# A change to a kernel

A Trainium2 kernel in raw Bass. Each change is traced through the code before it is run; then its result is given, and at the end why.

## The inputs

From the reference program:

~~~python
D_MODEL = 1024
BATCH = 1
SEQ = 1024
DEPTH = 1
HEAD_DIM = 64
D_MIX = D_MODEL
D_ATTN = D_MIX // 2
D_SGU = D_MIX - D_ATTN
N_ATTN_HEADS = D_ATTN // HEAD_DIM
N_SGU_GROUPS = D_SGU // HEAD_DIM
SGU_GROUP_DIM = D_SGU // N_SGU_GROUPS
D_IN_PROJ = 3 * D_ATTN + 2 * D_SGU
DILATED_BRANCHES = ((128, 1), (512, 4), (2048, 16))
SGU_CHUNK = 128
D_FF = 4 * D_MODEL
N_REL_BUCKETS = 32
REL_MAX_DISTANCE = 1024
RMS_EPS = 1e-6
LN_EPS = 1e-5
NEG_INF = -1e30
N_HEADS = 8
N_KV_HEADS = 2
ATTN_WIDTH = N_HEADS * HEAD_DIM
CONV_CH = D_MODEL - ATTN_WIDTH
N_IDX_HEADS = 8
IDX_DIM = 64
TOPK_MAX = 256
CONV_K = 31
D_FF_2 = 4 * D_MODEL
ROPE_THETA = 500000.0
Q_BLOCK = 128
EPS = 1e-6
SPLITS = (ATTN_WIDTH, N_KV_HEADS * HEAD_DIM, N_KV_HEADS * HEAD_DIM,
          N_IDX_HEADS * IDX_DIM, IDX_DIM, N_IDX_HEADS, 2 * CONV_CH)
D_IN = ATTN_WIDTH + 4 * N_KV_HEADS * HEAD_DIM // 2 + N_IDX_HEADS * IDX_DIM + IDX_DIM + N_IDX_HEADS + 2 * CONV_CH
_drawn_inputs = setup_inputs
def setup_inputs(seed=0):
    out = dict(first_inputs(seed))
    for name, value in second_inputs(seed + 1).items():
        if name != "x":
            out[name + "_2"] = value
    return out
def setup_inputs(seed=0):
    import zlib
    import numpy as np
    out = dict(_drawn_inputs(seed))
    spreads = {}
    factors = {'sgu_ln_b': 5.699,
     'b_ada_2': 6.038,
     'g_mix_2': 8.0,
     'conv_b_2': 56.694,
     'conv_norm_g_2': 44.689,
     'conv_norm_b_2': 64.0,
     'g_mlp_2': 8.0,
     'g_final_2': 8.408}
    for name, (base, spread) in spreads.items():
        noise = np.random.default_rng([zlib.crc32(name.encode()), seed]).standard_normal(out[name].shape)
        drawn = base * np.exp(spread * noise) if base else spread * noise
        out[name] = __import__('jax').numpy.asarray(drawn.astype(out[name].dtype))
    for name, factor in factors.items():
        out[name] = (out[name] * factor).astype(out[name].dtype)
    return out
~~~

## The kernel

This version passes the check below. Parts that the changes do not touch are left out, as marked.

~~~python
from contextlib import ExitStack
import numpy as np
import concourse.bass as bass
from concourse import mybir
F32 = mybir.dt.float32
F32R = mybir.dt.float32r
U32 = mybir.dt.uint32
U8 = mybir.dt.uint8
I32 = mybir.dt.int32
ACT = mybir.ActivationFunctionType
ALU = mybir.AluOpType
AX = mybir.AxisListType
P = 128
S = 1024
D = 1024
KT_N = D // P
# ... lines 17 to 40 left out
OUT1 = IN1 + N_IN1
FFN1 = OUT1 + 8
# ... lines 43 to 68 left out
A_XT = A_WLO + 8192
A_XH = A_XT + 32768
A_XL = A_XH + 32768
A_R = A_XL + 32768
N_STRIP = 512
N_TABLE = 2 * S + 2 * N_STRIP
N_SCORE = sum(P * (i + 1) for i in range(TOPK_TILE, NT))
def score_at(i):
    return sum(P * (j + 1) for j in range(TOPK_TILE, i))
# ... lines 78 to 142 left out
    def __init__(self, sem, n=0):
        self.sem, self.n = sem, n
# ... lines 145 to 151 left out
def build(nc, slabs, ada, xT, vecs, lnrow, sgu_wT, rel_bias, positions, consts, hot, outT, dbg=None):
# ... lines 153 to 155 left out
    def sem(name):
        return ctx.enter_context(nc.semaphore(name))
# ... lines 158 to 162 left out
    def small(name, n, dt=F32):
        t = at(name, [P, n], small_at[0], dt)
        small_at[0] += -(-4 * n // 32) * 32
        assert small_at[0] <= A_RAW
# ... lines 167 to 193 left out
    assert A_V + 8 * NT * ATT + 2 * S <= nc.sbuf_usable_end
# ... lines 195 to 211 left out
    ADA = [at(f"ADA{b}", [P, KT_N, P], A_R + 65536 + 4096 * b) for b in range(4)]
    RED = at("RED", [P, 12, P], A_XT + 15872)
# ... lines 214 to 221 left out
    assert A_R + 79872 + 4096 <= nc.sbuf_usable_end and A_WHI + 14336 + 2048 <= A_XT
# ... lines 223 to 243 left out
    assert o <= nc.sbuf_usable_end
# ... lines 245 to 251 left out
    assert A_COS + 12288 + 2 * 4224 <= nc.sbuf_usable_end
# ... lines 253 to 276 left out
    assert o <= A_XH
# ... lines 278 to 297 left out
    silc = small("silc", 8)
# ... lines 299 to 304 left out
    keep = small("keep", NQ, U32)
    mag = small("mag", NQ, U32)
    cand = small("cand", NQ, U32)
    thr = small("thr", NQ)
    above_mag = small("above_mag", NQ)
    eye = small("eye", CB)
    phase_b = small("phase_b", 4 * PHASES)
    raw_loaded = [sem(f"raw_loaded{b}") for b in range(2)]
    hi_ready, lo_ready = sem("hi_ready"), sem("lo_ready")
    slab_done = sem("slab_done")
    psum_free = [sem(f"psum_free{b}") for b in range(2)]
    params_loaded, sgu_loaded = sem("params_loaded"), sem("sgu_loaded")
    tile_loaded = [sem(f"tile_loaded{k}") for k in range(KT_N)]
    hot_loaded, tab_made, tab_stored = sem("hot_loaded"), sem("tab_made"), sem("tab_stored")
    tab_copied = sem("tab_copied")
    bias_loaded = [sem(f"bias_loaded{b}") for b in range(2)]
    x_hi, x_split = sem("x_hi"), sem("x_split")
    turned_in, turned, turn_out = sem("turned_in"), sem("turned"), sem("turn_out")
    sq_ready, sq_used = sem("sq_ready"), sem("sq_used")
    stat_ready, var_ready, root_ready = sem("stat_ready"), sem("var_ready"), sem("root_ready")
    rstd_ready, spread_ready, hf_ready = sem("rstd_ready"), sem("spread_ready"), sem("hf_ready")
    strip_loaded = [sem(f"strip_loaded{b}") for b in range(2)]
    row_loaded = [sem(f"row_loaded{b}") for b in range(2)]
    keys_rounded, queries_rounded, query_pad = sem("keys_rounded"), sem("queries_rounded"), sem("query_pad")
    operands_ready, ones_set = sem("operands_ready"), sem("ones_set")
    zeros_set, lows_ready = sem("zeros_set"), sem("lows_ready")
    values_ready = sem("values_ready")
    guard_scores, guard_taken = sem("guard_scores"), sem("guard_taken")
    row_ready, row_made = sem("row_ready"), sem("row_made")
    st_ready, st_taken, pt_ready, pt_used = sem("st_ready"), sem("st_taken"), sem("pt_ready"), sem("pt_used")
    sums_out = sem("sums_out")
    inverse_ready, att_scaled = sem("inverse_ready"), sem("att_scaled")
    least_scores, least_taken, shift_ready = sem("least_scores"), sem("least_taken"), sem("shift_ready")
    s2_ready, p2_ready, p2_used = sem("s2_ready"), sem("p2_ready"), sem("p2_used")
    sums2_out, inverse2_ready, att2_scaled = sem("sums2_out"), sem("inverse2_ready"), sem("att2_scaled")
    consts_ready, ones2_set = sem("consts_ready"), sem("ones2_set")
    eye_ready, wt_zero, wt_ready, wt_moved = sem("eye_ready"), sem("wt_zero"), sem("wt_ready"), sem("wt_moved")
    phases_ready, band_ready, conv_used, conv_out = sem("phases_ready"), sem("band_ready"), sem("conv_used"), sem("conv_out")
    conv_evicted = sem("conv_evicted")
    masks_made = sem("masks_made")
    first_scaled = sem("first_scaled")
    odd_ready, odd_used, even_ready, even_used = sem("odd_ready"), sem("odd_used"), sem("even_ready"), sem("even_used")
    stack_hi, stack_lo = sem("stack_hi"), sem("stack_lo")
    mixed_ready, mixed_mm, gated = sem("mixed_ready"), sem("mixed_mm"), sem("gated")
    dve_seq, act_seq, pool_seq = sem("dve_seq"), sem("act_seq"), sem("pool_seq")
    xre_loaded = [sem(f"xre_loaded{b}") for b in range(4)]
    xt_ready = sem("xt_ready")
    spilled, x_back = sem("spilled"), sem("x_back")
# ... lines 353 to 359 stand in the diff
    raw_copied = sem("raw_copied")
    ki_doubled, wi_turned, wi_ready = sem("ki_doubled"), sem("wi_turned"), sem("wi_ready")
    idx_scores, idx_relu, idx_added, idx_masked = sem("idx_scores"), sem("idx_relu"), sem("idx_added"), sem("idx_masked")
    v2_turned, v2_ready = sem("v2_turned"), sem("v2_ready")
    cu_raw, sig_ready, glu_ready = sem("cu_raw"), sem("sig_ready"), sem("glu_ready")
    conv_ready, conv_mean, conv_centred = sem("conv_ready"), sem("conv_mean"), sem("conv_centred")
    cand_ready, act_counted = sem("cand_ready"), sem("act_counted")
    unit_done, unit_hi, unit_lo, sums_made = sem("unit_done"), sem("unit_hi"), sem("unit_lo"), sem("sums_made")
    relued, squared, op_hi, op_lo, op_made = sem("relued"), sem("squared"), sem("op_hi"), sem("op_lo"), sem("op_made")
    bank_read, early_loaded = sem("bank_read"), sem("early_loaded")
    cleared, out_stored, mask01 = sem("cleared"), sem("out_stored"), sem("mask01")
    def V(name, k=0):
        c = VCOL[name] + k
        return vec[:, c:c + 1]
    flat = lambda t: t[:, :, :].rearrange("p a b -> p (a b)")
    Gf, TPf = [flat(t) for t in G], [flat(t) for t in TP]
    UNITS2 = [(i, r) for i in range(NT) for r in ((0, 1) if i < NT - 1 else (1, 0))]
    STEPS = [(u, c) for u, (i, r) in enumerate(UNITS2) for c in range(i + 1)]
    last_step = [max(n for n, (v, _) in enumerate(STEPS) if v == u) for u in range(len(UNITS2))]
    MIN_AHEAD = 2
    def least_by(n):
        u, c = STEPS[n]
        ahead, length = u + MIN_AHEAD, UNITS2[u][0] + 1
        return min(4 * ahead + 4 * (c + 1) // length, 4 * len(UNITS2))
    def mask_of(i):
        return MASKS[:, score_at(i):score_at(i + 1)]
    def diagonal(u):
        return (DGM if u < len(UNITS2) - 2 else DGM_LAST)[u % 2]
    def least_out(p):
        i = UNITS2[p // 4][0]
        return TPf[0][:, (p % 2) * HALF:(p % 2) * HALF + (i + 1) * P] if i < 4 else TPf[0][:, 0:(i + 1) * P]
    PE_TILES = 3
    PE_GROUPS = PHASES * PE_TILES
    FIRST_STEP, CONV_STEPS = 3, 54
    PHASES_OF_TILE, OUT_OF_TILE = 16 * PHASES * PHASES, 16 * PHASES * PHASES
    def band_of(n):
        return BAND[n % 3] if n < PHASES else BAND[3 + n % 2]
    def conv_by(n):
        total = BLOCKS * (PE_GROUPS - PHASES)
        return min(max(total * (n + 1 - FIRST_STEP) // CONV_STEPS, 0), total)
    def conv_end(n):
        return FIRST_STEP + CONV_STEPS * (n + 1 - PHASES) / (PE_GROUPS - PHASES)
    dve_taps = [(j, tap) for j in range(PE_TILES, 4) for tap in range(CONV_K)]
    TAPS_OF_UNIT = [0, 0, 0, 1, 1, 2, 1, 2, 2, 3, 2, 4, 4, 5, 4, 0] if dve_taps else [0] * 16
    assert sum(TAPS_OF_UNIT) == len(dve_taps)
    ACT_TILES, DVE_TILES = (1, 2, 5), (0, 3, 4)
    bits_beside = {m: 2 if m <= 10 and m != 5 else 3 for m in range(4, 17)}
    bits_beside[16] = BITS - sum(v for m, v in bits_beside.items() if m < 16)
    def halves(h):
        a, b = slice(0, DH), slice(DH, P)
        return (b, a) if h % 2 else (a, b)
    GUARD_AHEAD = 12
    GUARD_EARLY = 10
    PV_BEHIND = 3
    OPERAND_AT = (0, 1, 3, 4)
    ROUND_AT = 6
    def near_window(t):
        return min(max(P * t - DH, 0), S - 2 * P)
    def near_keys(back, t):
        return back[:, S - P * (t + 1):S - P * t]
    def far_keys(back, tile):
        c, a = divmod(tile, 2)
        first = S - 1 - c - 4 * (P * a + P - 1)
        return back[:, first:first + 4 * P - 3:4]
    by_class = lambda t: t.rearrange("p (u c) -> p c u", c=4)
    def near_queries(q, t):
        u0 = near_window(t) // 4
        return q.rearrange("p (c u) -> p c u", c=4)[:, :, u0:u0 + DH]
    def guard_out(p):
        return G[p % 2] if p < GUARD_EARLY else TP[0]
    def strip(h, d):
        s_ = STRIP[h % 2][:, 0, :] if d < 4 else STRIP[h % 2][:, 1, :]
        if d < 4:
            offs = [near_window(t) - P * t + P for t in (2 * d, 2 * d + 1)]
            dims = [[offs[1] - offs[0], 2], [1, 4], [4, DH]]
        else:
            offs = [P, 0]
            dims = [[-P, 2], [1, 2 * P]]
        return bass.AP(tensor=s_.tensor, offset=s_.offset + offs[0], ap=[list(s_.ap[0])] + dims)
    def taken(g):
        return psum_free[g % 2], g // 2 + 2
    def slabs_of(eng, g0, first, last, body):
        pairs = (last - first) // 2
        if pairs >= 2:
            with eng.Fori(0, pairs) as t:
                for j in range(2):
                    g = g0 + first + j
                    body(t * 2 + (first + j), t * 2 + g, g % 2, t + g // 2)
            first += 2 * pairs
        for m in range(first, last):
# ... lines 450 to 455 stand in the diff
    SQUARES_FROM, STAT_AT, MEANS_AT = len(STEPS) - 8, len(STEPS) - 3, FIRST_STEP + CONV_STEPS + 5
    SPREAD_AT = STAT_AT + 2
    LAST2 = len(UNITS2) - 1
    assert [u for u in range(len(UNITS2)) if last_step[u] + PV_BEHIND >= len(STEPS)] == [LAST2]
    def slab_of(unit):
        return FFN2 + FF_SLAB_AT[unit[:2]]
    def early(unit):
        return unit[0] == PAIR and unit[1] >= LAST_PART + 2 and unit[2] == 0
    def unit_source(unit):
        kind, n, v = unit
        if early(unit):
            return EARLY_RAW[:, n % 2, :]
        block = raw[slab_of(unit) % 2][:, :].rearrange("p (a n) -> p a n", n=UNIT_COLS)
        if kind == UP:
            return block[:, v, :]
        return WSUM[n % 2][:, SUM_OF[v], :] if v in SUM_OF else block[:, RAW_OF[v], :]
    def freed_by(r):
        return UNIT_AT[RING_UNITS[r - RING]] + 1
    PREPARE_AT = {}
    for r in range(FIRST_PREPARED, len(RING_UNITS)):
        step = max(freed_by(k) - 1 for k in range(RING, r + 1)) if r >= RING else -1
        PREPARE_AT.setdefault(step, []).append(r)
    def bank_of(pair, q):
        if q in (3, 5):
            return G[(FFN2 + UP_SLABS - 1) % 2][:, 1, :] if pair == PAIRS - 1 else TP[1][:, 1, :]
        if q == 2:
            return TP[1][:, 0, :]
        return G[(FFN2 + UP_SLABS - 2) % 2][:, pair % 2, :] if pair >= LAST_PART + 2 else TP[0][:, pair % 2, :]
    def tile_done(n):
        return UNIT_AT[(UP, n, 3)]
    def tile_step(n):
        return UNIT_AT[(UP, n + 1, 1)] if n % FF_TILES == 0 and n else tile_done(n)
    TILES_AT = {}
    for n in range(UP_SLABS):
        for stage in range(3):
            TILES_AT.setdefault(tile_step(n) + (stage if n < UP_SLABS - 1 else min(stage, 1)), []).append((n, stage))
    halves_of = lambda t: t.rearrange("p (a n) -> p a n", a=2)
    SQUARED_TILE = [t for p in range(FF_TILES) for t in (p + 4, p)]
    block = ctx.enter_context(nc.Block())
    @block.sync
    def _(sp):
        def load(g, b):
            sp.dma_start(raw[b][:, :], slabs[bass.ds(g, 1), :, :].rearrange("a p n -> p (a n)")
                         if not isinstance(g, int) else slabs[g, :, :]).then_inc(raw_loaded[b], 16)
        for k in range(KT_N):
            sp.dma_start(XT[:, k, :], xT_v[:, k, :]).then_inc(tile_loaded[k], 16)
        sp.dma_start(cst[:, :], consts).then_inc(params_loaded, 16)
        load(0, 0)
        sp.dma_start(vec[:, :], vecs).then_inc(params_loaded, 16)
        load(1, 1)
        first_loop, last_loop = (IN2 + 16 - 2) // 2, (OUT2 + 3 - 1) // 2
        assert IN2 % 2 == 0 and OUT2 % 2 == 1
        def next_slab(g):
            sp.wait_ge(lo_ready, g - 1)
            load(g, g % 2)
        def load_pairs(first, end):
            with sp.Fori(first, end) as t:
                for j in range(2):
                    sp.wait_ge(lo_ready, t * 2 + (1 + j))
                    load(t * 2 + (2 + j), j)
        def to_phases(j):
            sp.wait_ge(glu_ready, j + 1)
            sp.wait_ge(pool_seq, 3)
            sp.wait_ge(roped, 10)
            if j > 1:
                sp.wait_ge(conv_out, OUT_OF_TILE * (j - 1))
            for q in range(PHASES):
                for g in range(PHASES):
                    sp.dma_start(XP[j % 2][CB * q:CB * (q + 1), g, :], CUQ[CB * g:CB * (g + 1), j, q, :]).then_inc(phases_ready, 16)
        def to_channels(j, g):
            sp.wait_ge(conv_evicted, PHASES * j + g + 1)
            if j == 0:
                sp.wait_ge(conv_used, PHASES)
                sp.wait_ge(wt_moved, 1)
            for at_p in range(PHASES):
                p = PHASES - 1 - at_p
                sp.dma_start(YC[CB * g:CB * (g + 1), j, p * S // PHASES:(p + 1) * S // PHASES],
# ... lines 533 to 544 stand in the diff
        for a in range(N_ADA):
            if a % ADA_PER_SLAB == 0:
                next_slab(3 + a // ADA_PER_SLAB)
            ada_load(a)
            if a % 4 == 3 and a >= 7:
                sums_spill(a // 4 - 1)
        for g in range(3 + N_ADA // ADA_PER_SLAB, OUT1):
            next_slab(g)
        sums_spill(N_ADA // 4 - 1)
        sp.wait_ge(guard_scores, NT * (HEADS - 1))
        next_slab(OUT1)
        sp.wait_ge(guard_scores, NT * HEADS)
        next_slab(OUT1 + 1)
        load_pairs(OUT1 // 2, first_loop)
        next_slab(IN2 + 16)
        to_phases(0)
        next_slab(IN2 + 17)
        next_slab(IN2 + 18)
        to_phases(1)
        next_slab(OUT2)
        next_slab(OUT2 + 1)
        for j in range(PE_TILES):
            for g in range(PHASES):
                to_channels(j, g)
            if j + 2 < PE_TILES:
                to_phases(j + 2)
        next_slab(OUT2 + 2)
        load_pairs(last_loop, (FFN2 - 3) // 2 + 1)
        EARLY_AT = len(FF_SLABS) - 16
        for s in range(1, len(FF_SLABS)):
            kind, n = FF_SLABS[s]
            b = (FFN2 + s) % 2
            part, at_n = divmod(n, FF_TILES)
            first = FFN2 + 16 * (part // 2)
            if s < 4:
                sp.wait_ge(lo_ready, FFN2 + s - 1)
            else:
                sp.wait_ge(unit_lo, LAST_OF_SLAB[s - 2] + 1 - FIRST_PREPARED)
            if s == EARLY_AT:
                for e in range(2):
                    sp.dma_start(EARLY_RAW[:, e, :], slabs[FFN2 + 16 * GROUPS - 6 + e, :, HALF:HALF + UNIT_COLS]).then_inc(early_loaded, 16)
            if kind == UP:
                load(first + FF_TILES * (part % 2) + UP_ORDER[at_n], b)
            else:
                cols = slice(HALF * (part % 2), HALF * (part % 2 + 1))
                sp.dma_start(raw[b][:, :].rearrange("p (a n) -> p a n", a=2),
                             slabs[first + 8 + at_n:first + 8 + at_n + 5:4, :, cols].rearrange("a p n -> p a n")).then_inc(raw_loaded[b], 16)
        sp.wait_ge(out_stored, 16 * KT_N)
    @block.gpsimd
    def _(pool):
        pseq = Tally(pool_seq)
        pool.dma_start(HOT[0:33, :], hot).then_inc(hot_loaded, 16)
        pool.wait_ge(cleared, 1)
        pool.dma_start(RB[0:32, :], rel_bias).then_inc(hot_loaded, 16)
        pool.wait_ge(tab_copied, 1)
        pool.dma_start(tab_spill.rearrange("(h n) -> h n", h=HEADS), TAB[0:HEADS, :]).then_inc(tab_stored, 16)
        pool.wait_ge(tab_stored, 16)
        pool.wait_ge(x_split, KT_N)
        def load_bias(h):
            src = bass.AP(tensor=tab_spill.tensor, offset=h * N_TABLE + S - 896 - (P - 1),
                          ap=[[1, P], [1, 1920]])
            pool.dma_start(BIAS[h % 2][:, :], src).then_inc(bias_loaded[h % 2], 16)
        def load_strips(h):
            src = bass.AP(tensor=tab_spill.tensor, offset=h * N_TABLE + 2 * S, ap=[[1, P], [N_STRIP, 2], [1, 384]])
            pool.dma_start(STRIP[h % 2][:, :, :], src).then_inc(strip_loaded[h % 2], 16)
        pool.dma_start(SGW[:, :, :], sgu_wT.rearrange("p (g t) -> p g t", g=SGU_G)).then_inc(sgu_loaded, 16)
# ... lines 611 to 632 stand in the diff
        load_strips(0)
        load_strips(1)
        pool.wait_ge(lo_ready, OUT1)
        for b in range(2):
            other = halves(b)[1]
            one = ones[other, :].unsqueeze(1).broadcast_to([DH, NT, P])
            pool.tensor_tensor(QR[b][other, :].rearrange("p (t c) -> p t c", c=P), one, one, ALU.subtract).then_inc(query_pad, 1)
        pool.wait_ge(turned, 16)
        pool.wait_ge(slab_done, 1 + OUT1)
        for b in range(2):
            other = halves(b)[1]
            one = ones[other, :].unsqueeze(1).broadcast_to([DH, NT, P])
            for t in (KLO, QHR):
                pool.tensor_tensor(t[b][other, :].rearrange("p (t c) -> p t c", c=P), one, one, ALU.subtract).then_inc(zeros_set, 1)
        pool.wait_ge(zeros_set, 4)
        for b in range(2):
            row = halves(b)[1].start
            one = ones[row:row + 1, :].unsqueeze(1).broadcast_to([1, NT, P])
            pool.tensor_tensor(KLO[b][row:row + 1, :].rearrange("p (t c) -> p t c", c=P), one, one, ALU.mult).then_inc(ones_set, 1)
        def low_parts(h):
            own, other = halves(h)
            pool.wait_ge(ones_set, 4 if h else 2)
            if h:
                pool.wait_ge(values_ready, max(h, 2))
            if h > 2:
                pool.wait_ge(att_scaled, h - 2)
            in_class = lambda t: t.rearrange("p (c u) -> p c u", c=4)
            pool.wait_ge(operands_ready, 4 * h + 1)
            pool.tensor_tensor(in_class(QHL[h % 2][other, :]), by_class(QT[own, h // 2, :]),
                               in_class(QHL[h % 2][own, :].bitcast(F32)), ALU.subtract).then_inc(lows_ready, 1)
            pool.wait_ge(operands_ready, 4 * h + 2)
            pool.wait_ge(lows_ready, 2 * h + 1)
            pool.tensor_tensor(KLO[h % 2][own, ::-1], KT[own, h // 2, :], KH[h % 2][own, ::-1].bitcast(F32),
                               ALU.subtract).then_inc(lows_ready, 1)
            pool.wait_ge(lows_ready, 2 * h + 2)
        def scale_head(h):
            own = halves(h)[0]
            pool.wait_ge(inverse_ready, h + 1)
            pool.wait_ge(values_ready, min(h + 3, HEADS))
            if h:
                pool.wait_ge(att_scaled, h)
            pool.tensor_tensor(ATTN[h // 2][own, :], OL[h % 2][own, :], ATTN[h // 2][own, :], ALU.mult).then_inc(att_scaled, 1)
        def head_values(h):
            if h >= 2:
                pool.wait_ge(pt_used, NT * (h - 1))
            if h >= 3:
                pool.wait_ge(att_scaled, h - 2)
            pool.tensor_copy(VONE[h % 2][:, :, h % 2 * DH:(h % 2 + 1) * DH],
                             VV[:, :, h * DH:(h + 1) * DH]).then_inc(values_ready, 1)
# ... lines 682 to 722 left out
        pool.dma_start(POSI[:, :], positions.broadcast_to([P, S])).then_inc(pos_loaded, 16)
# ... lines 724 to 788 left out
        def weight_sums(pair):
# ... lines 790 to 795 left out
            pool.tensor_tensor(out[:, 0:2, :], quarter[:, 2, :].unsqueeze(1).broadcast_to([P, 2, UNIT_COLS]), quarter[:, 0:4:3, :],
# ... lines 797 to 808 left out
    def _(act):
# ... lines 810 to 852 left out
        act.activation(silc[:, :], vec[:, VCOL["c"]:VCOL["c"] + 8], ACT.Silu).then_inc(silc_ready, 1)
# ... lines 854 to 882 left out
        def round_queries(h):
# ... lines 884 to 886 left out
            else:
                act.wait_ge(lo_ready, OUT1)
# ... lines 889 to 941 left out
        def dilated_attention():
# ... lines 943 to 947 left out
            for n in range(NT * HEADS):
# ... lines 949 to 955 left out
                if n == NT * (HEADS - 1) + 1:
                    act.wait_ge(st_ready, NT * (HEADS - 1))
                    hi(OUT1, OUT1 % 2, OUT1 // 2)
# ... lines 959 to 969 left out
            hi(OUT1 + 1, (OUT1 + 1) % 2, (OUT1 + 1) // 2)
# ... lines 971 to 980 left out
        act.wait_ge(slab_done, 1 + OUT1)
# ... lines 982 to 996 left out
        out_squares(OUT1, ACC)
# ... lines 998 to 1012 left out
        def ffn(g0, which):
            def group(grp, last=False):
# ... lines 1015 to 1040 left out
            group(0)
            with act.Fori(1, GROUPS - 1) as grp:
                group(grp)
            group(GROUPS - 1, last=True)
# ... lines 1045 to 1061 left out
        act.wait_ge(mod_ready, 1)
# ... lines 1063 to 1088 left out
        def count_signs(bits):
            for _ in range(bits):
# ... lines 1091 to 1111 left out
        for m in range(5, N_IN2):
# ... lines 1113 to 1120 left out
            count_signs(bits_beside.get(m, 0))
# ... lines 1122 to 1261 left out
        for r in PREPARE_AT.get(-1, ()):
            unit_high(r)
        for at_u, (kind, n, v) in enumerate(FF_UNITS):
            for r in PREPARE_AT.get(at_u, ()):
# ... lines 1266 to 1268 left out
            for tile, stage in TILES_AT.get(at_u, ()):
# ... lines 1270 to 1277 left out
    def _(pe):
# ... lines 1279 to 1312 left out
        def fill(n, g):
            pe.wait_ge(lo_ready, g + 1)
            pe.wait_ge(psum_free[g % 2], g // 2 + 1)
            for _ in range(n):
# ... lines 1317 to 1320 left out
        def idle_products(n, k):
            for _ in range(n):
# ... lines 1323 to 1339 left out
        def norm_spread():
            t_rstd.wait(pe, 1)
            for t in range(NT):
                last = pe.matmul(TP[0][:, t // 4, t % 4 * P:(t % 4 + 1) * P], rstd[:, t:t + 1].broadcast_to([P, P]), ident,
# ... lines 1344 to 1414 left out
        def guard(p):
# ... lines 1416 to 1428 left out
            for _ in range(2 if p < NT else 1):
# ... lines 1430 to 1512 left out
        product_pair(OUT1, XH, XL, x_split, 8, order=(4, 5, 6, 7, 0, 1, 2, 3))
        slabs_of(pe, OUT1, 2, 8, x1)
        norm(FFN1, 22)
        def ffn(g0, which, xbase):
            def group(grp, m0=0):
# ... lines 1518 to 1523 left out
            if which == 0:
                product(g0 + 2, g0 % 2, g0 // 2 + 1, XH, XL, before_last=lambda: norm_stat(KT_N, SSQ))
                norm_spread()
                group(0, 3)
            else:
                group(0, 2)
            with pe.Fori(1, GROUPS - 1) as grp:
                group(grp)
            group(GROUPS - 1)
        ffn(FFN1, 0, 16)
        norm(IN2, 24, SSQF, SQF)
        def modulation_sums(first, end):
            pe.wait_ge(red_back, 16)
            for a in range(first, end):
                pe.matmul(TP[1][:, 1, a:a + 1], RED_BACK[:, a, :], ones[:, 0:1], start=True, stop=True).then_inc(mod_col, 1)
# ... lines 1539 to 1550 left out
        pe.wait_ge(mod_ready, 1)
        modulation_sums(32, N_ADA)
# ... lines 1553 to 1575 left out
        pe.wait_ge(mod_ready, 2)
# ... lines 1577 to 1637 left out
        def scores_by_key2(n):
# ... lines 1639 to 1650 left out
            pe.matmul(out, mask, UNIT[:, :].unsqueeze(1).broadcast_to([P, 4, P]), start=False, stop=True).then_inc(s2_ready, 1)
# ... lines 1652 to 1753 left out
        def last_fill(n):
            for _ in range(n):
# ... lines 1756 to 1762 left out
    def _(dve):
# ... lines 1764 to 1783 left out
        def add_square(k, sq=SQ, ssq=SSQ):
# ... lines 1785 to 1787 left out
            else:
                t_squ.wait(dve)
                t_squ.inc(dve.tensor_tensor(ssq[:, :], ssq[:, :], sq[k % 2][:, :], ALU.add))
        def reciprocal_root():
# ... lines 1792 to 1795 left out
            seq(dve.tensor_scalar(aa[:, :], aa[:, :], -0.5, 1.5, ALU.mult, ALU.add))
        def norm(width, eps, tiles=KT_N, sq=SQ, ssq=SSQ, first=0, stat=TP[1], between=None, last_on_pe=False, summed=None, ahead=None):
# ... lines 1798 to 1809 left out
            t_var.inc(dve.tensor_scalar(var[:, :], stat[:, 0, 0:NT], 1.0 / width, eps, ALU.mult, ALU.add))
# ... lines 1811 to 1816 left out
        def split_norm(scale, bias, base):
            def low(k):
# ... lines 1819 to 1822 left out
                else:
                    dve.scalar_tensor_tensor(out=XL[:, k, :], in0=HF[k % 2][:, :], scalar=bias(k), in1=hi_part,
                                             op0=ALU.add, op1=ALU.subtract).then_inc(x_split, 1)
# ... lines 1826 to 1834 left out
        def residual(src, gain, n0, behind=None):
            for k in range(KT_N):
# ... lines 1837 to 1839 left out
                t_xt.inc(dve.tensor_tensor(XT[:, k, :], src[:, k, :], XRE[:, k % 4, :], ALU.add))
                if behind and k:
                    behind(k - 1)
            if behind:
                behind(KT_N - 1)
        for k in range(KT_N):
            add_square(k)
        dve.wait_ge(tab_made, 1)
        for b, made in enumerate((Gf[0], Gf[1], TPf[0])):
            last = dve.tensor_scalar(TAB[0:HEADS, b * S:(b + 1) * S], made[0:HEADS, :], -1.0, None, ALU.mult)
        last.then_inc(tab_copied, 1)
        dve.wait_ge(params_loaded, 32)
        norm(D, RMS_EPS, first=KT_N, ahead=lambda: (lo(0, 0), lo(1, 1)))
        dve.wait_ge(tab_stored, 16)
        split_norm(lambda k: V("g_pre_mix", k), None, 0)
        def only_lo(m, g, b, h):
            lo(g + 1, 1 - b)
        def turned_tile(n):
            dve.wait_ge(turned, n + 1)
            dve.tensor_copy(NAT[:, n // 4, :, (n % 4) * P:(n % 4 + 1) * P],
                            TPf[n % 2].rearrange("p (t c) -> p t c", t=NT)).then_inc(turn_out, 1)
        mv3 = mv[:, :].rearrange("p (t c) -> p t c", c=2)
        def sgu_norm():
            dve.wait_ge(turn_out, 8)
            for t in range(NT):
                seq(dve.bn_stats(bn6[:, 6 * t:6 * t + 6], NAT[:, 1, t, :]))
                last = dve.bn_aggr(mv[:, 2 * t:2 * t + 2], bn6[:, 6 * t:6 * t + 6])
            seq(last)
            t_var.inc(dve.tensor_scalar(var[:, :], mv3[:, :, 1], SGU_EPS, None, ALU.add))
            t_var.wait(dve)
            reciprocal_root()
            seq(dve.tensor_tensor(rstd[:, :], y0[:, :], aa[:, :], ALU.mult))
            for t in range(NT):
                last = dve.tensor_scalar(NAT[:, 1, t, :], NAT[:, 1, t, :], mv3[:, t, 0:1], rstd[:, t:t + 1],
                                         ALU.subtract, ALU.mult)
            seq(last)
        def sgu_affine(r, op):
            last = dve.tensor_tensor(NAT[:, 1, :, :], NAT[:, 1, :, :],
                                     LNG[:, r, :].unsqueeze(1).broadcast_to([P, NT, ATT]), op)
            if r == 0:
                seq(last)
            else:
                last.then_inc(mixed_ready, 1)
        def gate(g):
            dve.wait_ge(mixed_mm, g + 1)
            z = NAT[:, 0, :, g * DH:(g + 1) * DH]
            dve.scalar_tensor_tensor(out=z, in0=TP[g % 2][:, 0, :].rearrange("p (n c) -> p n c", n=NT),
                                     scalar=V("sgu_b", g), in1=z, op0=ALU.add, op1=ALU.mult).then_inc(gated, 1)
        def turned_values(j):
# ... lines 1889 to 1899 stand in the diff
            if m == 11:
                sgu_affine(0, ALU.mult)
            if m == 12:
                sgu_affine(1, ALU.add)
# ... lines 1904 to 1911 stand in the diff
        def turned_lo(k0, n, base, xbase, between=None):
            for k in range(n):
                if between:
                    between(k)
                dve.wait_ge(turned, base + k + 1)
                dve.wait_ge(x_hi, xbase + k + 1)
                dve.tensor_tensor(XL[:, k0 + k, :], TPf[(base + k) % 2], XH[:, k0 + k, :].bitcast(F32),
                                  ALU.subtract).then_inc(x_split, 1)
        def guard(p):
            h, i = divmod(p, NT)
            if i == 0:
                dve.wait_ge(bias_loaded[h % 2], 16 * (h // 2 + 1))
                if h >= 2:
                    dve.wait_ge(row_made, h - 1)
            dve.wait_ge(guard_scores, p + 1)
            dve.wait_ge(guard_taken, p)
            col = NT * (h % 2) + i
            dve.tensor_tensor_reduce(out=JUNK1[:, :], in0=flat(guard_out(p)), in1=BIAS[h % 2][:, 896 - i * P:896 - i * P + S], scale=1.0,
                                     scalar=HIGHEST, op0=ALU.add, op1=ALU.min,
                                     accum_out=nega[:, col:col + 1]).then_inc(guard_taken, 1)
        def biased(n):
            h, d = divmod(n, NT)
            if d == 0:
                dve.wait_ge(strip_loaded[h % 2], 16 * (h // 2 + 1))
            dve.wait_ge(st_ready, n + 1)
            if n >= 4:
                dve.wait_ge(pt_used, n - 3)
            split = (lambda t: t.rearrange("p (j c u) -> p j c u", j=2, c=4)) if d < 4 else (
                lambda t: t.rearrange("p (j u) -> p j u", j=2))
            dve.tensor_tensor(split(PT[n % 4][:, :]), split(G[n % 4 // 2][:, n % 2, :]), strip(h, d), ALU.subtract).then_inc(st_taken, 1)
        def dilated_attention():
            guard(0)
            guard(1)
            turned_lo(4, 4, 16, 8, lambda k: guard(k + 2))
            for p in range(6, GUARD_AHEAD):
                guard(p)
            for n in range(NT * HEADS):
                biased(n)
                if n + GUARD_AHEAD < NT * HEADS:
                    guard(n + GUARD_AHEAD)
                if n == NT * HEADS - 5:
                    lo(OUT1, OUT1 % 2)
            lo(OUT1 + 1, (OUT1 + 1) % 2)
        dilated_attention()
        dve.wait_ge(pt_used, NT * HEADS)
        for k in range(4):
            dve.wait_ge(x_hi, 12 + k + 1)
            if k == 2:
                dve.wait_ge(att_scaled, HEADS)
            dve.tensor_tensor(XL[:, k, :], ATTN[k], XH[:, k, :].bitcast(F32), ALU.subtract).then_inc(x_split, 1)
        for m in range(8):
            g = OUT1 + m
# ... lines 1964 to 1975 left out
        dve.tensor_tensor(SSQ[:, :], ACC[:, 0, :], ACC[:, 1, :], ALU.add).then_inc(sq_used, 2)
        t_squ.n += 2
        for k in range(2, KT_N):
# ... lines 1979 to 1982 left out
            t_squ.inc(dve.tensor_tensor(SSQ[:, :], SSQ[:, :], ACC[:, k, :], ALU.add))
# ... lines 1984 to 1989 left out
        def angles(m):
# ... lines 1991 to 1993 left out
            if m in (9, 12):
                quarter = 0.25 if m == 9 else 0.0
                seq(dve.tensor_scalar(ROUND[:, :], TURN[:, :], float(1 / (2 * np.pi)), quarter, ALU.mult, ALU.add))
                seq(dve.tensor_scalar(ROUND[:, :], ROUND[:, :], MAGIC, MAGIC, ALU.add, ALU.subtract))
            if m in (10, 13):
                src, tab = TURN, ANG[m // 13]
                for c in (C1, C2, C3):
                    seq(dve.scalar_tensor_tensor(out=tab[:, :], in0=ROUND[:, :], scalar=-c, in1=src[:, :], op0=ALU.mult,
                                                 op1=ALU.add))
                    src = tab
            if m in (11, 14):
                quarter, tab = (0.25, ANG[0]) if m == 11 else (0.0, ANG[1])
                seq(dve.tensor_scalar(tab[:, :], tab[:, :], float(2 * np.pi * quarter), 3.1415925, ALU.add, ALU.min))
                dve.tensor_scalar(tab[:, :], tab[:, :], -3.1415925, None, ALU.max).then_inc(angle_ready, 1)
        def ffn(g0, which, scale):
            def group(grp, first=False, last=False):
                for m in range(16):
# ... lines 2011 to 2041 left out
                    else:
# ... lines 2043 to 2049 left out
                        else:
                            ins = dve.scalar_tensor_tensor(out=XT[:, m - 8, :], in0=Gf[b], scalar=scale(m - 8),
                                                           in1=XT[:, m - 8, :], op0=ALU.mult, op1=ALU.add)
# ... lines 2053 to 2055 left out
            group(0, first=(which == 0))
            with dve.Fori(1, GROUPS - 1) as grp:
                group(grp)
            group(GROUPS - 1, last=True)
        ffn(FFN1, 0, lambda k: 1.0)
        norm(D, RMS_EPS, KT_N, SQF, SSQF, first=7, between=lambda: lo(IN2 + 1, (IN2 + 1) % 2), last_on_pe=True)
        def add_even(k):
            if k % 2 == 0:
# ... lines 2064 to 2066 left out
                else:
                    dve.wait_ge(even_used, k // 2)
                    dve.tensor_tensor(SSQ[:, :], SSQ[:, :], SQ[0][:, :], ALU.add).then_inc(even_used, 1)
        residual(XT, lambda k: V("g_post_ffn", k), 2, add_even)
        def modulation(cols, norm_gain, at_scl, summed):
            dve.wait_ge(mod_col, summed)
            seq(dve.tensor_tensor(mod[:, cols], TP[1][:, 1, cols], vec[:, VCOL["b_ada"] + cols.start:VCOL["b_ada"] + cols.stop], ALU.add))
            dve.scalar_tensor_tensor(out=scl[:, at_scl:at_scl + 8], in0=mod[:, 3 * at_scl + 8:3 * at_scl + 16], scalar=1.0,
                                     in1=vec[:, VCOL[norm_gain]:VCOL[norm_gain] + 8], op0=ALU.add, op1=ALU.mult).then_inc(mod_ready, 1)
        norm(D, RMS_EPS, first=KT_N, summed=(odd_used, 4), ahead=lambda: modulation(slice(0, ADA_FIRST), "g_mix", 0, 32))
        dve.wait_ge(mod_ready, 1)
        split_norm(lambda k: scl[:, k:k + 1], lambda k: mod[:, k:k + 1], 24)
        modulation(slice(ADA_FIRST, N_ADA), "g_mlp", 8, N_ADA)
        def rope(m, dst):
# ... lines 2081 to 2085 left out
            dve.tensor_tensor(dst, dst, T1[:, :], ALU.add).then_inc(roped, 1)
# ... lines 2087 to 2095 left out
        for i in range(TOPK_TILE, NT):
            sc = SC[:, score_at(i):score_at(i + 1)]
            for h in range(HEADS):
# ... lines 2099 to 2103 left out
                else:
                    dve.wait_ge(idx_added, n)
                    dve.scalar_tensor_tensor(out=sc, in0=r, scalar=w, in1=sc, op0=ALU.mult, op1=ALU.add).then_inc(idx_added, 1)
# ... lines 2107 to 2109 left out
        def count(which, op, level):
            for r, n in enumerate(which):
                if r >= 2:
                    dve.wait_ge(dve_seq, d.n - 1)
                _, i, sc = tiles[n]
                d.inc(dve.tensor_scalar(JUNK[:, r % 2, 0:P * (i + 1)], sc, level(n), None, op, ALU.add,
                                        accum_out=cnt[:, n:n + 1]))
            d.wait(dve)
        def select_sign():
# ... lines 2119 to 2121 left out
            for n, i, sc in tiles:
                below = P * (i + 1) - TOPK + 1
                last = dve.tensor_scalar(need[:, n:n + 1], sgn[:, n:n + 1], float(TOPK - below), float(below),
                                         ALU.mult, ALU.add)
            seq(last)
            for n, i, sc in tiles:
                k = 2 if n in ACT_TILES else 1
                dve.tensor_scalar(most[:, n:n + 1], need[:, n:n + 1], -float(k), float(P * (i + 1) + k - 1),
                                  ALU.mult, ALU.add)
            dve.memset(mag[:, :], 0)
            seq(dve.tensor_scalar(sgn[:, :], sgn[:, :], 2.0, -1.0, ALU.mult, ALU.add))
# ... lines 2133 to 2142 left out
        def select_next():
            half_ulp = 2.0 ** -24 * (1 + 2.0 ** -23)
            magf = mag[:, :].bitcast(F32)
            seq(dve.scalar_tensor_tensor(out=above_mag[:, :], in0=magf, scalar=half_ulp, in1=magf, op0=ALU.mult,
                                         op1=ALU.add))
# ... lines 2148 to 2152 left out
        def mask_step(i, k):
# ... lines 2154 to 2163 left out
            elif k == 2:
                d.inc(dve.tensor_tensor_scan(rank, equal, equal, 0.0, ALU.add, ALU.max))
            elif k == 3:
                d.inc(dve.tensor_scalar(out_of, sc, thr[:, n:n + 1], None, ALU.is_le, ALU.add, accum_out=cnt[:, n:n + 1]))
            elif k == 4:
                seq(dve.tensor_scalar(need[:, n:n + 1], cnt[:, n:n + 1], BIG, (TOPK - w) * BIG, ALU.mult, ALU.add))
# ... lines 2170 to 2189 left out
        def band(n):
# ... lines 2191 to 2200 left out
            dve.tensor_tensor(band_of(n)[:, :, :], eye[:, :].unsqueeze(1).broadcast_to([P, PHASES * BLOCKS, CB]),
                              WT[j > 0][:, j, g, :].unsqueeze(2).broadcast_to([P, PHASES * BLOCKS, CB]), ALU.mult).then_inc(band_ready, 1)
        bits = list(range(BITS - 1, -1, -1))
        select_sign()
        for _ in range(bits_beside[4]):
            select_bit(bits.pop(0))
        for m in range(5, 19):
# ... lines 2208 to 2220 left out
            for _ in range(bits_beside.get(m, 0)):
# ... lines 2222 to 2236 left out
        def least_taken_by(p):
# ... lines 2238 to 2246 left out
            dve.tensor_tensor_reduce(out=JUNK2[:, 0:(i + 1) * P], in0=least_out(p), in1=bias, scale=1.0, scalar=HIGHEST,
                                     op0=ALU.add, op1=ALU.min, accum_out=least_col[:, p:p + 1]).then_inc(least_taken, 1)
# ... lines 2249 to 2251 left out
        def conv_taps(first, end):
            for k in range(first, end):
# ... lines 2254 to 2256 left out
                if tap == 0:
                    dve.wait_ge(phases_ready, PHASES_OF_TILE)
                    ins = dve.tensor_scalar(so_far, src, w, V("conv_b", j), ALU.mult, ALU.add)
                elif tap < CONV_K - 1:
                    dve.wait_ge(dve_seq, tap_done[j])
                    ins = dve.scalar_tensor_tensor(out=so_far, in0=src, scalar=w, in1=so_far, op0=ALU.mult, op1=ALU.add)
                else:
# ... lines 2264 to 2267 left out
                    ins = dve.scalar_tensor_tensor(out=in_time(YC[:, j, :]), in0=of_time(src), scalar=w, in1=of_time(so_far),
                                                   op0=ALU.mult, op1=ALU.add)
# ... lines 2270 to 2278 left out
        for u in range(-MIN_AHEAD, len(UNITS2)):
            ahead = u + MIN_AHEAD
            taps, done = TAPS_OF_UNIT[u] if u >= 0 else 0, sum(TAPS_OF_UNIT[:max(u, 0)])
# ... lines 2282 to 2307 left out
        for j in range(4):
            dve.scalar_tensor_tensor(out=YC[:, j, :], in0=TPf[0], scalar=-1.0 / ATT, in1=YC[:, j, :], op0=ALU.mult,
                                     op1=ALU.add).then_inc(conv_centred, 1)
# ... lines 2311 to 2329 left out
        for m in range(8):
# ... lines 2331 to 2335 left out
            dve.scalar_tensor_tensor(out=XT[:, m, :], in0=Gf[g % 2], scalar=mod[:, 16 + m:17 + m], in1=XT[:, m, :],
                                     op0=ALU.mult, op1=ALU.add).then_inc(psum_free[g % 2], 1)
# ... lines 2338 to 2343 left out
        def read_bank(pair, q):
# ... lines 2345 to 2352 left out
            dve.scalar_tensor_tensor(out=out, in0=bank_of(pair, q), scalar=mod[:, 40 + m:41 + m], in1=out, op0=ALU.mult,
                                     op1=ALU.add).then_inc(bank_read, 1)
        def operand_low(n, stage):
# ... lines 2356 to 2368 left out
            elif n % 2 and stage == 1:
                dve.wait_ge(squared, n + 1)
                dve.wait_ge(op_lo, lows + 2)
                dve.tensor_tensor(halves_of(left), halves_of(left), own[:, HALF:S].unsqueeze(1).broadcast_to([P, 2, HALF]),
                                  ALU.add).then_inc(op_made, 1)
# ... lines 2374 to 2381 left out
        for r in PREPARE_AT.get(-1, ()):
            unit_low(r)
        for at_u, (kind, n, v) in enumerate(FF_UNITS):
            for pair, q in READS_AT.get(at_u, ()):
                read_bank(pair, q)
            for r in PREPARE_AT.get(at_u, ()):
                unit_low(r)
            for tile, stage in TILES_AT.get(at_u, ()):
# ... lines 2390 to 2393 left out
        norm(D, RMS_EPS, KT_N, SQF, SSQF, first=6, last_on_pe=True)
# ... lines 2395 to 2405 left out
def kernel(**inputs):
# ... lines 2407 to 2442 left out
    arrays = {
        "slabs": slabs, "ada": in_slabs(a["w_ada_2"][0]), "xT": a["x"][0].T,
        "vecs": np.concatenate([packed[name] for name, _ in VECS], axis=1),
# ... lines 2446 to 2459 left out
~~~

## The check

Each version is built for the chip and then run in the instruction-level simulator with its race detector on. The run must end, and the outputs must be finite and agree with the reference within bounds. A version can fail by a data race, a semaphore race, a deadlock, NaN or inf, wrong values, a read of memory that it has not written, or a refusal by the build. The simulator fills memory that was never written with NaN and refuses most reads of bytes that still belong to an earlier tile.

## Change 1, to the kernel above

~~~diff
--- before.py
+++ after.py
@@ -353,7 +353,8 @@
     usq_ready, u_hi, u_split = sem("usq_ready"), sem("u_hi"), sem("u_split")
     ada_loaded = [sem(f"ada_loaded{b}") for b in range(4)]
     red_spilled, red_back = sem("red_spilled"), sem("red_back")
-    ada_part, ada_red, mod_col, mod_ready = sem("ada_part"), sem("ada_red"), sem("mod_col"), sem("mod_ready")
+    ada_part, even_red, odd_red = sem("ada_part"), sem("even_red"), sem("odd_red")
+    mod_col, mod_ready = sem("mod_col"), sem("mod_ready")
     silc_ready = sem("silc_ready")
     pos_loaded, angle_ready, rope_ready = sem("pos_loaded"), sem("angle_ready"), sem("rope_ready")
     swapped, roped = sem("swapped"), sem("roped")
@@ -450,6 +451,8 @@
             g = g0 + m
             body(m, g, g % 2, g // 2)
     N_ADA, ADA_FIRST, ADA_PER_SLAB = 48, 16, 3
+    ODD_OF_SLAB = {3: 1, 4: 2, 5: 1, 6: 2, 7: 2, 8: 1, 9: 2, 12: 3, 13: 2, 14: 2, 15: 2, 16: 2, 17: 2}
+    assert 2 * sum(ODD_OF_SLAB.values()) == N_ADA
     N_HF_BEFORE_OUT = 8 * 3 + 4
     PAIR_LAG = 2
     in_time = lambda t: t.rearrange("p (q n) -> p n q", q=PHASES)
@@ -533,12 +536,13 @@
                              XP[j % 2][CB * at_p:CB * (at_p + 1), g, 0:S // PHASES]).then_inc(conv_out, 16)
         def ada_load(a):
             if a >= 4:
-                sp.wait_ge(ada_red, a - 3)
+                sp.wait_ge((even_red, odd_red)[a % 2], (a - 4) // 2 + 1)
             else:
                 sp.wait_ge(x_split, KT_N)
             sp.dma_start(ADA[a % 4][:, :, :].rearrange("p k n -> p (k n)"), ada[a, :, :]).then_inc(ada_loaded[a % 4], 16)
         def sums_spill(group):
-            sp.wait_ge(ada_red, 4 * group + 4)
+            sp.wait_ge(even_red, 2 * group + 2)
+            sp.wait_ge(odd_red, 2 * group + 2)
             sp.dma_start(red_spill[group, :, :], RED[:, 4 * (group % 3):4 * (group % 3) + 4, :].rearrange("p a n -> p (a n)")
                          ).then_inc(red_spilled, 16)
         next_slab(2)
@@ -611,22 +615,25 @@
         for r in range(2):
             pool.dma_start(LNG[:, r, :], lnrow[r:r + 1, :].broadcast_to([P, ATT])).then_inc(sgu_loaded, 16)
         load_bias(0)
+        def scaled(a):
+            pool.wait_ge(ada_loaded[a % 4], 16 * (a // 4 + 1))
+            pool.tensor_tensor(ADA[a % 4][:, :, :], ADA[a % 4][:, :, :], silc[:, :].unsqueeze(2).broadcast_to([P, KT_N, P]),
+                               ALU.mult).then_inc(ada_part, 1)
         def part_sums(a):
-            tile, at_a = ADA[a % 4], 3 * a
-            pool.wait_ge(ada_loaded[a % 4], 16 * (a // 4 + 1))
-            pool.tensor_tensor(tile[:, :, :], tile[:, :, :], silc[:, :].unsqueeze(2).broadcast_to([P, KT_N, P]),
-                               ALU.mult).then_inc(ada_part, 1)
-            pool.wait_ge(ada_part, at_a + 1)
+            tile, before = ADA[a % 4], 2 * a
+            pool.wait_ge(ada_part, before + 1)
             pool.tensor_tensor(tile[:, 0:4, :], tile[:, 0:4, :], tile[:, 4:8, :], ALU.add).then_inc(ada_part, 1)
-            pool.wait_ge(ada_part, at_a + 2)
+            pool.wait_ge(ada_part, before + 2)
             pool.tensor_tensor(tile[:, 0:2, :], tile[:, 0:2, :], tile[:, 2:4, :], ALU.add).then_inc(ada_part, 1)
-            pool.wait_ge(ada_part, at_a + 3)
+            pool.wait_ge(ada_part, before + 3)
             if a >= 12:
                 pool.wait_ge(red_spilled, 16 * (a // 4 - 2))
-            pool.tensor_tensor(RED[:, a % 12, :], tile[:, 0, :], tile[:, 1, :], ALU.add).then_inc(ada_red, 1)
+            pool.tensor_tensor(RED[:, a % 12, :], tile[:, 0, :], tile[:, 1, :], ALU.add).then_inc(even_red, 1)
         pool.wait_ge(silc_ready, 1)
-        for a in range(N_ADA):
+        for a in range(0, N_ADA, 2):
+            scaled(a)
             part_sums(a)
+            scaled(a + 1)
         pool.wait_ge(red_spilled, 4 * N_ADA)
         load_bias(1)
         pool.wait_ge(gated, SGU_G)
@@ -1889,11 +1896,20 @@
             for which in (1, 0):
                 dve.wait_ge(turned, 8 + 2 * j + 2 - which)
                 dve.tensor_copy(VV[:, which * NT:(which + 1) * NT, j * P:(j + 1) * P], TPf[1 - which].rearrange("p (t c) -> p t c", t=NT)).then_inc(turn_out, 1)
+        def odd_sum(a):
+            dve.wait_ge(ada_part, 2 * a + 2)
+            if a >= 12:
+                dve.wait_ge(red_spilled, 16 * (a // 4 - 2))
+            dve.tensor_reduce(RED[:, a % 12, :], ADA[a % 4][:, :, :].rearrange("p k n -> p n k"), AX.X, ALU.add).then_inc(odd_red, 1)
+        next_odd = 1
         for m in range(20):
             if 0 < m < N_IN1 - 1:
                 lo(IN1 + m + 1, (m + 1) % 2)
             if 2 <= m < 10:
                 turned_tile(m - 2)
+            for _ in range(ODD_OF_SLAB.get(m, 0)):
+                odd_sum(next_odd)
+                next_odd += 2
             if m == 10:
                 sgu_norm()
                 dve.wait_ge(sgu_loaded, 48)
@@ -1904,8 +1920,10 @@
             if 13 <= m < 17:
                 gate(2 * m - 26)
                 gate(2 * m - 25)
+            if m == 18:
+                dve.wait_ge(even_red, N_ADA // 2)
+                dve.wait_ge(odd_red, N_ADA // 2)
             if m >= 18:
-                dve.wait_ge(ada_red, N_ADA)
                 turned_values(m - 18)
         turned_values(2)
         turned_values(3)
~~~

### Trace

**Step 1. The hunks in order.**
- Semaphores: `ada_red` goes; `even_red` and `odd_red` come.
- `ODD_OF_SLAB` says how many odd sums DVE makes at each slab index m, with an assert on the total.
- `ada_load` and `sums_spill` on SP wait on the new pair. Buffers: `ADA[a % 4]`, `RED[:, a % 12, :]`, `red_spill`.
- Pool: `scaled(a)` for every a, `part_sums(a)` for even a only; `ada_part` is numbered anew.
- DVE: `odd_sum(a)` reduces an odd tile into `RED`, placed in the m loop after `lo` and `turned_tile`.
- DVE: at m == 18 both counts are awaited, once.

**Step 2. `ada_part` numbering.** One pair gives `scaled(a)` one increment, `part_sums(a)` two (its last add goes to `even_red`), and `scaled(a + 1)` one: four per pair, so 2a before even a.
- a=0: waits 1, 2, 3; `scaled(1)` makes 4. `odd_sum(1)` waits 2*1+2 = 4.
- a=24: waits 49, 50, 51; `scaled(25)` makes 52. `odd_sum(25)` waits 52.
- a=46: waits 93, 94, 95; `scaled(47)` makes 96. `odd_sum(47)` waits 96.

Can `scaled(a + 2)` meet the wait meant for `scaled(a + 1)`? No wait on `ada_part` stands between them. The Trainium skill's GPSIMD page says an instruction completes when all eight cores are done, and the TensorE page gives each Q7 strict FIFO. Every core therefore finishes the first before the second, so the increments come in order. The count holds.

**Step 3. Slot reuse of `ADA`.** `ada_load(4)` waits `even_red` 1 (a=0), `ada_load(5)` waits `odd_red` 1 (a=1), `ada_load(27)` waits `odd_red` (27-4)//2+1 = 12, which is a=23, and `ada_load(47)` waits 22, which is a=43. Each names the previous holder of that slot, and its last reader makes the increment. No overwrite here.

**Step 4. Reuse of `RED`.** `sums_spill(group)` waits 2*group+2 on both semaphores; group 0 needs even 0, 2 and odd 1, 3, and group 11 needs 24 of each. Writers from a=12 on wait `red_spilled` 16*(a//4-2): 16 for a=12 and for a=13, which is the spill of group 0. Pool and DVE write different rows of `RED`. Closed by `if a >= 12:` in both functions.

**Step 5. Operand of `odd_sum`.** The tile `[P, 8, 128]` is viewed as p n k; the innermost reduce gives `[P, 128]`, the shape of `RED[:, a % 12, :]`. It is SBUF fp32 on VectorE, along the free dimension, with dim 0 untouched. Legal. The sum has the same eight terms, so only rounding moves.

**Step 6. Do SP and DVE now wait on each other?** Formerly Pool alone freed the `ADA` slots; now DVE frees the odd ones, and DVE's own `lo` needs slabs that SP loads in the same stream. SP's order is `next_slab(3 + a // ADA_PER_SLAB)` at a = 0, 3, 6, ..., then `ada_load(a)`. Slab g = 3+k is loaded only after all `ada_load` calls below 3k have been issued.

DVE at index m first runs `lo(IN1 + m + 1, ...)`, then the odd sums. The line defining `IN1` is left out, but `lo(0, 0)` and `lo(1, 1)` come in `ahead`, and `IN1 + m + 1` at m=1 must be the next slab, 2; thus `IN1` is 0. `lo` at m uses slab m+1.

So `lo` at m needs `ada_load` issued up to 3(m-2)-1 = 3m-7, and with it the odd sums up to 3m-11.

Odd sums done by the end of each m: m=3: 1; 4: 3; 5: 4; 6: 6; 7: 8; 8: 9; 9: 11; 10: 11; 11: 11; 12: 14; 13: 16; 14: 18; 15: 20; 16: 22; 17: 24. The assert 2*24 = 48 passes.

Largest odd tile needed before `lo` at m, against the largest done at m-1:
- m=4: 1 needed, 1 done.
- m=5: 3, 5 done.
- m=6: 7, 7 done.
- m=7: 9, 11 done.
- m=8: 13, 15 done.
- m=9: 15, 17 done.
- m=10: 19, 21 done.
- m=11: 21, 21 done.
- m=12: 25 needed, 21 done. Short.
- m=13: 27, 27 done.

**Step 7. The short trip run by hand.** After m=9 `odd_red` reaches 11 (tile 21). The table has no key 10 or 11.
- SP at a=24: `next_slab(11)`, loads 24, 25 (`odd_red` 11, met) and 26 (`even_red` 12, from Pool).
- SP at a=27: `next_slab(12)` waits `lo_ready` 11, met; slab 12 is loaded. Then `ada_load(27)` waits `odd_red` 12, that is `odd_sum(23)`.
- DVE m=10: `lo(11)`, `sgu_norm()`. m=11: `lo(12)`, an affine. m=12: `lo(13, 1)`.
- Slab 13 is loaded by `next_slab(13)` at a=30, behind the blocked `ada_load(27)`.
- `odd_sum(23)` stands after `lo(13, 1)` in m=12.

Could another source free SP? `odd_red` is incremented only in `odd_sum`. Could `lo(13)` go ahead without the slab? Its body is left out, but it forms the low part of raw slab 13, whose only load is `load(13, 1)` on SP. VectorE is strict FIFO, so a later `odd_sum` cannot pass it. The cycle is closed: DVE waits for slab 13, SP waits for `odd_red` 12, and `odd_red` 12 waits for DVE. No timing changes it.

**Step 8. Is Pool or the spill able to fail sooner?** Pool would wait at `scaled(27)` for its load, after `part_sums(26)` with `red_spilled` 64 (group 3). Group 3 needs odd tiles up to 15, done by m=7. Earlier `odd_sum` calls have their loads: `odd_sum(21)` at m=9 needs `ada_load(21)`, which needs tile 17, done at m=8. Nothing stops before m=12.

**Step 9. The later count.** At m == 18, 24 of each would be met, and `turned_values` would follow, with `pool.wait_ge(red_spilled, 4 * N_ADA)` = 192 = 12 spills. These are consistent but not reached.

**Step 10. Weighing.** The semaphore numbering, slot reuse and `RED` reuse are sound. The schedule table is the fault: two odd sums too few are placed before m=12, so SP and DVE should stop for ever at slab 13, on every schedule. The remaining doubt lies in the unseen body of `lo`. The forecast is a deadlock.

Verdict before the run: it deadlocks (chance of passing: 4 in 100).

### Result

The version deadlocked.

~~~text
DeadlockException: Deadlock detected!
simulate(): machine quiescent with 10 timeline(s) still parked — deadlock:
  Core 0: SP waits for DVE, DVE waits for ACT, ACT waits for SP.
  The program has branches, so an instruction said to be still to come may never run.
  Core 0: SP is stuck at I-324 (DMACopy, kernel.py:542): odd_red (Sem211) is 11 and must be >= 12. DVE I-16330 (TensorReduce, kernel.py:1903) would add 1, but comes 2 instructions after I-16327, where DVE is stuck; 12 more instructions would add to it.
  Core 0: DVE is stuck at I-16327 (TensorTensor, kernel.py:1789): hi_ready (Sem102) is 13 and must be >= 14. ACT I-1833 (Activation, kernel.py:829) would add 1, but comes 1 instruction after I-20498, where ACT is stuck; 89 more instructions would add to it.
  Core 0: ACT is stuck at I-20498 (FusedRegOps, just before kernel.py:829): raw_loaded1 (Sem101) is 96 and must be >= 112. SP I-333 (DMACopy, kernel.py:501) would add 16, but comes 5 instructions after I-324, where SP is stuck; 40 more instructions would add to it.
  Core 0: PL is stuck at I-888 (TensorTensor, kernel.py:620): ada_loaded3 (Sem206) is 96 and must be >= 112. SP I-324 (DMACopy, kernel.py:542
~~~

## Trying a fix

Step 7 found it: `odd_red` 11 against 12 holds SP at `ada_load(27)`; `hi_ready` 13 against 14 and `raw_loaded1` 96 against 112 both mean slab 13. The message is cut in PL's line. `ODD_OF_SLAB` must give 13 odd sums before m=12.

~~~diff
--- before.py
+++ after.py
@@ -452,5 +452,5 @@
             body(m, g, g % 2, g // 2)
     N_ADA, ADA_FIRST, ADA_PER_SLAB = 48, 16, 3
-    ODD_OF_SLAB = {3: 1, 4: 2, 5: 1, 6: 2, 7: 2, 8: 1, 9: 2, 12: 3, 13: 2, 14: 2, 15: 2, 16: 2, 17: 2}
+    ODD_OF_SLAB = {3: 1, 4: 2, 5: 1, 6: 2, 7: 2, 8: 1, 9: 2, 10: 1, 11: 1, 12: 1, 13: 2, 14: 2, 15: 2, 16: 2, 17: 2}
     assert 2 * sum(ODD_OF_SLAB.values()) == N_ADA
     N_HF_BEFORE_OUT = 8 * 3 + 4
~~~

The totals become 12, 13 and 14 after m=10, 11 and 12; tiles 25 and 27 are then summed before `lo(13)` and `lo(14)` need them. Later totals stay 16 to 24, each enough, and the assert still gives 48. Tiles 23 and 25 need only slabs 10 and 11, already allowed, so the earlier sums close no new cycle. The remaining risk is a race or wrong value after m=12, which the deadlock hid. Chance of passing: 88 in 100.

The patched version passed the check.

The patched version was not run on a chip. The patch cures the fault: the frees that SP demands now precede the `lo` calls that wait for its slabs. Every sum stays on the engine that change 1 gave it. Two sums move from m = 12, one ahead of `sgu_norm()` and one ahead of `sgu_affine(0, ALU.mult)`.

## Why change 1 failed

The deciding rule is that an engine's stream runs in order, so a wait that hangs on an increment from later in the same stream is never met. It comes from the code and the message. Before change 1 Pool alone freed the slots, and DVE waited for `ada_red` only from m = 18. A chip would likely hang too: the Trainium skill's page on debugging hangs names an unsatisfiable set of waits as a cause.

The trace in hindsight. The forecast of a deadlock was right, and steps 6 and 7 decided it; the passing run of the patched version, which changes only the table, bears out their account.

Step 6 inferred `IN1` as 0 with its line left out, and step 7 inferred what the unseen body of `lo` needs; the seventh load awaited on `raw_loaded1`, which is slab 13, bears both out. The trace left out ACT, the middle link through `hi_ready`. Pool parked on `ada_loaded3` agrees with step 8's `scaled(27)`.

To carry over. When work that frees a load buffer moves to an engine whose own stream needs later loads from the same issuing queue, compare for every trip the frees that queue demands before the next load with those the engine has already made. A gap in the schedule table can leave a later trip short: here no entry at m = 10 and m = 11 left m = 12 short, whose own sums come after its `lo`.
